# A change to a kernel

A Trainium2 kernel in raw Bass. Each change is traced through the code before it is run; then its result is given, and at the end why.

## The inputs

From the reference program:

~~~python
D_MODEL = 1024
BATCH = 1
SEQ = 512
DEPTH = 1
DEC_BATCH = 8
DEC_SEQ = 1
PAST_LEN = 512
PAGE_SIZE = 128
SSD_HEADS = 16
SSD_HEAD_DIM = 64
SSD_WIDTH = SSD_HEADS * SSD_HEAD_DIM
SSD_GROUPS = 2
SSD_STATE = 128
SSD_CONV = 4
SSD_CONV_DIM = SSD_WIDTH + 2 * SSD_GROUPS * SSD_STATE
SSD_CHUNK = 128
SC_WIDTH = 512
SC_CONV = 3
SB_HEADS = 8
SB_HEAD_DIM = 64
SB_WIDTH = SB_HEADS * SB_HEAD_DIM
SB_BLOCK = 128
SB_BIAS_INIT = -6.0
N_BRANCHES = 3
D_FF = 2816
EPS = 1e-6
IN_SPLITS = (N_BRANCHES * D_MODEL, SSD_WIDTH, SSD_CONV_DIM, SSD_HEADS,
             SC_WIDTH, SC_WIDTH, SC_WIDTH, SB_WIDTH, SB_WIDTH, SB_WIDTH)
IN_COLS = sum(IN_SPLITS)
kernel_name = "hybrid_ssd_shortconv_stickbreaking_macaron_step"
~~~

The reference program's inputs, by name, type and shape:

~~~text
x_prompt: float32 [1, 512, 1024]
x_sample: float32 [8, 1, 1024]
cache_sb_k: float32 [1, 40, 128, 8, 64]
cache_sb_v: float32 [1, 40, 128, 8, 64]
page_table: int32 [8, 4]
state_ssd: float32 [1, 8, 16, 64, 128]
state_ssd_conv: float32 [1, 8, 3, 1536]
state_sc_conv: float32 [1, 8, 2, 512]
ffn1_norm: float32 [1, 1024]
ffn1_w_gate: float32 [1, 1024, 2816]
ffn1_w_up: float32 [1, 1024, 2816]
ffn1_w_down: float32 [1, 2816, 1024]
mix_norm: float32 [1, 1024]
w_in: float32 [1, 1024, 8720]
gate_bias: float32 [1, 3072]
ssd_conv_w: float32 [1, 4, 1536]
ssd_conv_b: float32 [1, 1536]
ssd_dt_bias: float32 [1, 16]
ssd_a_log: float32 [1, 16]
ssd_d: float32 [1, 16]
ssd_norm: float32 [1, 1024]
sc_conv_w: float32 [1, 3, 512]
sb_q_norm: float32 [1, 64]
sb_k_norm: float32 [1, 64]
sb_logit_bias: float32 [1, 8]
w_proj_a: float32 [1, 1024, 1024]
w_proj_b: float32 [1, 512, 1024]
w_proj_c: float32 [1, 512, 1024]
w_out: float32 [1, 1024, 1024]
ffn2_norm: float32 [1, 1024]
ffn2_w_gate: float32 [1, 1024, 2816]
ffn2_w_up: float32 [1, 1024, 2816]
ffn2_w_down: float32 [1, 2816, 1024]
~~~

## The kernel

This version passes the check below. Parts that the changes do not touch are left out, as marked.

~~~python
from contextlib import ExitStack
import concourse.bass as bass
from concourse import mybir
F32 = mybir.dt.float32
F32R = mybir.dt.float32r
I32 = mybir.dt.int32
ALU = mybir.AluOpType
ACT = mybir.ActivationFunctionType
AX_X = mybir.AxisListType.X
ds = bass.ds
P = 128
D = 1024
NP = 512
NS = 8
T = NP + NS
HALF = T // 2
DT = D // P
D_FF = 2816
FT = D_FF // P
EPS = 1e-6
HD = 64
SB_HEADS = 8
SB_T = SB_HEADS * HD // P
PAGES = 4
SSD_HEADS = 16
SSD_T = SSD_HEADS * HD // P
GROUPS = 2
GT = SSD_T // GROUPS
CH = NP // P
XBC_T = SSD_T + 2 * GROUPS
SC_T = 4
# ... lines 32 to 36 left out
COL_SCC = COL_SCB + SC_T * P
COL_SCX = COL_SCC + SC_T * P
COL_Q = COL_SCX + SC_T * P
COL_K = COL_Q + SB_T * P
COL_V = COL_K + SB_T * P
KMAX = 8
STAGES = 4
# ... lines 44 to 50 stand in the diff
GATE_SLOTS = 4
SLOTS = 4
# ... lines 53 to 56 left out
U_GATE, O_GATE = U_ATT + 8 * SB_T, O_ATT + 8 * SB_T
U_SSD, O_SSD = U_GATE + GATES - G_POST, O_GATE + GATES - G_POST
U_POST, O_POST = U_SSD + 3 * SC_T, O_SSD + 3 * SC_T
U_MERGE, O_MERGE = U_POST + G_POST, O_POST + G_POST
# ... lines 61 to 65 left out
SCORE_AT = [0, 512, 1024, 896]
SCORE_W = [512, 384, 256, 128]
# ... lines 68 to 71 left out
        self.sem, self.n = sem, n
    def now(self, i, k=0):
        return self.n * i + (self.n + k + 1)
    def before(self, i, k=0):
# ... lines 76 to 78 left out
        self.eng, self.sem, self.n, self.step = eng, sem, 0, 0
# ... lines 80 to 88 left out
def build(nc, ins, outs):
    ctx = ExitStack()
    with ctx:
        def sb(name, shape, dt=F32):
            return ctx.enter_context(nc.sbuf_tensor(name, shape, dt))
        def sem(name):
            return ctx.enter_context(nc.semaphore(name))
# ... lines 96 to 101 left out
        w_hi = sb("w_hi", [P, SPLITS, KMAX, P], F32R)
        w_lo = sb("w_lo", [P, SPLITS, KMAX, P], F32R)
        rstd = sb("rstd", [P, T])
        sumsq = sb("sumsq", [P, T])
        sq = sb("sq", [P, T])
        silu = sb("silu", [P, T])
        prod = sb("prod", [P, T])
        ones = sb("ones", [P, P])
        ident = sb("ident", [P, P])
        upto = sb("upto", [P, P])
        after = sb("after", [P, P])
# ... lines 113 to 115 left out
        conv_w = sb("conv_w", [P, 5, XBC_T])
# ... lines 117 to 121 left out
        eps = sb("eps", [P, 1])
        one = sb("one", [P, 1])
        table = sb("table", [1, NS * PAGES], I32)
        ps = ctx.enter_context(nc.psum_tensor("ps", [P, 8, 512], F32))
        flat = ps[:, :, :].rearrange("p b c -> p (b c)")
        def plan(at, *tenants):
            made = []
            for name, shape, dt in tenants:
                size = 4
                for n in shape[1:]:
                    size *= n
                made.append(nc.alloc_sbuf_tensor_at(name, shape, dt, offset=arena_at + at))
                at += (size + 31) // 32 * 32
            assert at <= ARENA, (tenants[0][0], at, ARENA)
            return made + [at]
        x, after_x = plan(0, ("x", [P, DT, T], F32))
        hid_hi, hid_lo, _ = plan(after_x, ("hid_hi", [P, FT, T], F32R), ("hid_lo", [P, FT, T], F32R))
# ... lines 139 to 151 stand in the diff
            ("lg", [P, 2, SCORES], F32), ("spl", [P, 2, SCORES], F32), ("strict", [P, P], F32))
        pages, q_row, qb, zd, lgd, spd, end_sample = plan(
            end_branch, ("pages", [P, SLOTS, PAGES, 512], F32), ("q_row", [SB_T * NS, P], F32),
            ("qb", [P, SB_T, NS, P], F32), ("zd", [P, PAGES, NS, SB_HEADS], F32),
            ("lgd", [P, PAGES, NS, SB_HEADS], F32), ("spd", [P, PAGES, NS, SB_HEADS], F32))
        expand, _ = plan(end_sample - 4 * 3 * 256 - 4 * NS * 512, ("expand", [SSD_HEADS, SSD_T, P], F32))
        (bt, ct, dt_tok, la_tok, cs_tok, to_end, ch_dec, cs_t, sprev, scprev, cdec, ctmp, dtda, dtda_t, xdd, bc_row,
# ... lines 159 to 181 left out
        def acc(o):
            return ps[:, 2 * (o % 2):2 * (o % 2) + 2, 0:HALF]
        def halves(ap):
            return ap.rearrange("p (a b) -> p a b", a=2)
# ... lines 186 to 188 left out
        unit_split = sem("unit_split")
        hi_ready = sem("hi_ready")
        unit_done = sem("unit_done")
        acc_read = sem("acc_read")
# ... lines 193 to 205 left out
        out_written = sem("out_written")
# ... lines 207 to 218 left out
        v_turned = signal("v_turned", 1)
        v_tok_ready = signal("v_tok_ready", 1)
# ... lines 221 to 241 left out
        taild_ready = sem("taild_ready")
        wd_raw = sem("wd_raw")
# ... lines 244 to 249 stand in the diff
        cb_ready = sem("cb_ready")
        yc_sampled = sem("yc_sampled")
# ... lines 252 to 255 left out
        prep_d = sem("prep_d")
# ... lines 257 to 259 left out
        zs_ready = sem("zs_ready")
# ... lines 261 to 277 left out
        y_ready = signal("y_ready", 2)
# ... lines 279 to 282 left out
        sample_done = signal("sample_done", 2)
        ysq_ready = sem("ysq_ready")
        ysum_ready = sem("ysum_ready")
        ysum_spread = sem("ysum_spread")
        yroot_ready = sem("yroot_ready")
        yhi_ready = sem("yhi_ready")
        yprod_ready = sem("yprod_ready")
        y_split = sem("y_split")
        gate_landed = [sem(f"gate_landed{b}") for b in range(GATE_SLOTS)]
        gate_open = sem("gate_open")
        b_done = sem("b_done")
# ... lines 294 to 305 left out
        def round_unit(u0, step, kt):
            s, r = u0 % STAGES, u0 % SPLITS
            nc.scalar.wait_ge(w_landed[s], 16 * (u0 // STAGES + 1) + 16 // STAGES * step)
            nc.scalar.wait_ge(unit_done, u0 + 1 + step)
            nc.scalar.activation(w_hi[:, r, 0:kt, :], stage[:, s, 0:kt, :], ACT.Copy).then_inc(hi_ready, 1)
        def rest_unit(u0, step, kt):
            s, r = u0 % STAGES, u0 % SPLITS
            nc.vector.wait_ge(hi_ready, u0 + 1 + step)
            nc.vector.tensor_tensor(w_lo[:, r, 0:kt, :], stage[:, s, 0:kt, :], w_hi[:, r, 0:kt, :].bitcast(F32),
                                    ALU.subtract).then_inc(unit_split, 1)
# ... lines 316 to 462 left out
        def _(act):
# ... lines 464 to 539 left out
            def pass_gate(g, step=0, first=(U_GATE, O_GATE)):
                round_unit(first[0] + g + 1, step, DT)
                keep_gate(first[1] + g, g, step)
# ... lines 543 to 556 left out
            act.wait_ge(prep_d, 2)
            nc.scalar.activation(row_l, row_s, ACT.Ln).then_inc(prep_a, 1)
            act.wait_ge(wd_raw, 1)
            nc.scalar.activation(zd[:, :, :, :], zd[:, :, :, :], ACT.Exp).then_inc(wd_ready, 1)
            pass_gate(G0_PREP + 1)
            act.wait_ge(prep_d, 3)
            nc.scalar.activation(dtda_t[:, 1, :], la_t[:, NP:T], ACT.Exp).then_inc(prep_a, 1)
            pass_gate(G0_PREP + 2)
            act.wait_ge(prep_d, 5)
            nc.scalar.activation(to_end[:, :, :], to_end[:, :, :], ACT.Exp).then_inc(prep_a, 1)
            nc.scalar.activation(ch_dec[:, :, :], flat[:, 7 * 512:7 * 512 + CH * SSD_HEADS].rearrange(
                "p (c h) -> p c h", c=CH), ACT.Exp).then_inc(prep_a, 1)
# ... lines 569 to 583 stand in the diff
                act.wait_ge(cs_spread.sem, cs_spread.now(0, h - 2))
                nc.scalar.activation(head_cs[e], cs_t[:, 0:NP], ACT.Copy, scale=ident[0:SSD_HEADS, h:h + 1]
                                     ).then_inc(head_cs_ready.sem, 1)
            def decays(t, e):
                act.wait_ge(seg_ready.sem, seg_ready.now(0, 2 * t + e))
                nc.scalar.activation(csc[:, e, :], ps[:, (6, 4)[e], :], ACT.Exp).then_inc(ecs_ready.sem, 1)
                nc.scalar.activation(gbuf[:, e, :], gbuf[:, e, :], ACT.Exp).then_inc(decay_ready.sem, 1)
            silus(0)
            act.wait_ge(prep_d, 7)
            for e in range(2):
                pick(0, e)
# ... lines 595 to 619 stand in the diff
                slot = n % GATE_SLOTS
                act.wait_ge(gate_landed[slot], 16 * (n // GATE_SLOTS + 1))
                nc.scalar.activation(gates[:, slot, :], gates[:, slot, :], ACT.Sigmoid, bias=gate_b[:, column:column + 1]
                                     ).then_inc(gate_open, 1)
            for c in range(DT):
# ... lines 625 to 644 stand in the diff
                open_gate(2 * DT + c)
                act.wait_ge(merged, c + 1)
                nc.scalar.activation(m_hi[:, c, :], (prod, silu)[c % 2][:, :], ACT.Copy).then_inc(m_hi_ready, 1)
            for c in range(DT):
                round_unit(U_OUT + c + 1, 0, DT)
# ... lines 650 to 654 left out
        def _(dve):
            link = Chain(dve, dve_step)
            dve.sem_inc(unit_split, STAGES)
# ... lines 658 to 726 left out
            with dve.Fori(0, SB_T) as t:
# ... lines 728 to 760 left out
                take(0, halves(qr[:, :]))
                dve.wait_ge(kv_written, 32 * t + 32)
                take(1, halves(kr[:, :]))
                take(2, halves(vr[:, :]))
                for k, (raw, hat, inv) in enumerate(((qr, qh, sq), (kr, kh, prod))):
                    dve.wait_ge(qk_root.sem, qk_root.now(t, k))
                    nc.vector.scalar_tensor_tensor(hat[:, :], raw[:, :], qk_g[:, k:k + 1], inv[:, :], ALU.mult,
# ... lines 768 to 776 stand in the diff
                softplus(0)
# ... lines 778 to 783 stand in the diff
                scaled(xb[:, ds(3 * t, 1), 3:3 + T].rearrange("p o (a b) -> p (o a) b", a=2), O_ATT + 5
                       ).then_inc(acc_read, 1)
                bias_z(1)
                mask_weights(0)
                rest_unit(U_ATT + 7, up, DT)
                softplus(1)
                wait_unit(dve, U_ATT + 6, up)
                scaled(xb[:, ds(3 * t + 1, 1), 3:3 + T].rearrange("p o (a b) -> p (o a) b", a=2), O_ATT + 6
                       ).then_inc(acc_read, 1)
# ... lines 793 to 796 left out
                scaled(xb[:, ds(3 * t + 2, 1), 3:3 + T].rearrange("p o (a b) -> p (o a) b", a=2), O_ATT + 7
                       ).then_inc(acc_read, 1)
                dve.wait_ge(pv_done.sem, pv_done.now(t, 1))
                nc.vector.tensor_copy(yc[:, ds(t, 1), 0:NP], ps[:, 7:8, :]).then_inc(yc_ready.sem, 1)
            link.end(SB_T)
            dve.wait_ge(q_turned, 1)
            nc.vector.tensor_copy(q_row[:, :], ps[0:SB_T * NS, 4, 0:P]).then_inc(q_row_ready, 1)
            dve.wait_ge(qk_normed.sem, qk_normed.now(SB_T - 1, 1))
# ... lines 805 to 812 stand in the diff
                    dve.wait_ge(kq_ready.sem, kq_ready.now(i, b))
                    nc.vector.tensor_reduce(zd[:, :, ds(SLOTS * i + b, 1), :].rearrange("p g o h -> p (g o) h"),
                                            pages[:, b, :, :].rearrange("p g (h d) -> p g h d", d=HD), AX_X, ALU.add
# ... lines 816 to 821 left out
            R = SSD_HEADS
            nc.vector.tensor_scalar(dt_t[:, :], dt_t[:, :], ssd_rows[:, 0:1], None, ALU.add).then_inc(prep_d, 1)
# ... lines 824 to 844 left out
            nc.vector.tensor_scalar(la_t[:, :], dt_t[:, :], ssd_rows[:, 1:2], -1.0, ALU.mult, ALU.mult
                                    ).then_inc(prep_d, 1)
# ... lines 847 to 850 left out
            nc.vector.tensor_copy(la_tok[:, :, :], ps[:, 5, 0:CH * R].rearrange(tok, c=CH)).then_inc(prep_d, 1)
# ... lines 852 to 854 left out
            nc.vector.tensor_tensor(to_end[:, :, :], ps[:, 7, 0:CH * R].rearrange(tok, c=CH), cs_tok[:, :, :],
                                    ALU.subtract).then_inc(prep_d, 1)
            pass_gate(G0_PREP + 3)
            dve.wait_ge(prep_p, 3)
# ... lines 859 to 877 stand in the diff
            link(nc.vector.tensor_tensor(cdec[:, :, :], sprev[:, :, 0, :], tap(0), ALU.mult))
            for src, k in ((sprev[:, :, 1, :], 1), (sprev[:, :, 2, :], 2), (xb[:, :, 3 + NP:3 + T], 3)):
# ... lines 880 to 886 stand in the diff
            tile_conv(0)
            dve.wait_ge(prep_a, 11)
            link(nc.vector.tensor_tensor(xdd[:, :, :], cdec[:, 0:SSD_T, :], dtda[:, :, 0, :], ALU.mult))
            dve.wait_ge(bc_turned, 1)
            nc.vector.tensor_copy(bc_row[:, :], ps[0:2 * GROUPS * NS, 4, 0:P]).then_inc(bc_row_ready, 1)
            with dve.Fori(0, NS // SLOTS) as i:
# ... lines 893 to 898 left out
            for e in range(2):
                rows = slice(HD * e, HD * e + HD)
                nc.vector.tensor_copy(yc[rows, :, NP:T], pvd[rows, e]).then_inc(yc_sampled, 1)
# ... lines 902 to 905 left out
            for g in range(GROUPS):
                dve.wait_ge(cb_made, g + 1)
                chunks = "p (c l) -> p c l"
                nc.vector.tensor_tensor(cb[:, g, :].rearrange(chunks, c=CH), ps[:, 6 + g, :].rearrange(chunks, c=CH),
                                        upto[:, :].unsqueeze(1).broadcast_to([P, CH, P]), ALU.mult
# ... lines 911 to 916 stand in the diff
                                        ps[:, 4, :].rearrange("p (c h d) -> p c h d", c=CH, h=2),
                                        dt_tok[:, :, 2 * t:2 * t + 2].unsqueeze(3).broadcast_to([P, CH, 2, HD]),
                                        ALU.mult).then_inc(xd_ready.sem, 1)
            def tile_states(t):
# ... lines 921 to 923 left out
                last = nc.vector.tensor_copy(hin[:, 1, :], ps[:, 5, 0:P])
                for c in range(1, CH):
                    link(last)
                    for e in range(2):
                        cols = slice(HD * e, HD * e + HD)
                        last = nc.vector.scalar_tensor_tensor(
# ... lines 930 to 932 left out
            def head_seg(t, e):
                h = 2 * t + e
                dve.wait_ge(cs_spread.sem, cs_spread.now(0, h))
                for c in range(CH):
                    last = nc.vector.tensor_scalar(gbuf[:, e, P * c:P * c + P], ps[:, (6, 4)[e], P * c:P * c + P],
# ... lines 938 to 943 left out
            def tile_y(t):
                x_t = xs[t % 2]
                dve.wait_ge(y_summed.sem, y_summed.now(0, t))
                link(nc.vector.scalar_tensor_tensor(x_t, x_t, ssd_cols[:, 0, t:t + 1], ps[:, 7, :], ALU.mult, ALU.add))
                nc.vector.tensor_tensor(zs[:, t, 0:NP], zs[:, t, 0:NP], x_t, ALU.mult).then_inc(y_ready.sem, 1)
            def sample_outer(t):
                if t % GT == 0:
                    dve.wait_ge(bc_landed, 32 * (t // GT + 1))
                nc.vector.tensor_tensor(stmp[:, :, :], bb[:, :, :],
                                        xdd[:, t, :].unsqueeze(2).broadcast_to([P, NS, P]), ALU.mult
                                        ).then_inc(outer_ready.sem, 1)
            def sample_y(t):
                dve.wait_ge(state_ready.sem, state_ready.now(0, t))
                link(nc.vector.tensor_tensor(stmp[:, :, :], state[:, t % 2, :, :], cbb[:, :, :], ALU.mult))
                link(nc.vector.tensor_reduce(ydec[:, :], stmp[:, :, :], AX_X, ALU.add))
                link(nc.vector.scalar_tensor_tensor(ydec[:, :], cdec[:, t, :], ssd_cols[:, 0, t:t + 1], ydec[:, :],
                                                    ALU.mult, ALU.add))
                nc.vector.tensor_tensor(zs[:, t, NP:T], zs[:, t, NP:T], ydec[:, :], ALU.mult
                                        ).then_inc(sample_done.sem, 1)
            def sc_unit(it, j):
                u, o = U_SSD + 3 * it + j, O_SSD + 3 * it + j
                wait_unit(dve, u)
                if j == 0:
                    scaled(halves(silu[:, :]), o).then_inc(acc_read, 1)
                    wait_output(dve, o)
                    link(nc.vector.tensor_tensor(silu[:, :], silu[:, :], rstd[:, :], ALU.mult))
                elif j == 1:
                    nc.vector.tensor_tensor(halves(scx[:, 2:2 + T]), acc(o), halves(silu[:, :]), ALU.mult
                                            ).then_inc(acc_read, 1)
                    wait_output(dve, o)
                    nc.vector.tensor_copy(sctail[:, it, :], scx[:, NP:2 + T]).then_inc(sc_tail_copied, 1)
                    link(nc.vector.tensor_scalar(prod[:, 0:NP], scx[:, 0:NP], sc_w[:, 0, it:it + 1], None, ALU.mult))
                    for n in range(1, 3):
                        link(nc.vector.scalar_tensor_tensor(prod[:, 0:NP], scx[:, n:n + NP], sc_w[:, n, it:it + 1],
                                                            prod[:, 0:NP], ALU.mult, ALU.add))
                    link(nc.vector.tensor_scalar(prod[:, NP:T], scx[:, 2 + NP:2 + T], sc_w[:, 2, it:it + 1], None,
                                                 ALU.mult))
                    for n in range(2):
                        link(nc.vector.scalar_tensor_tensor(prod[:, NP:T], scprev[:, it, n, :],
                                                            sc_w[:, n, it:it + 1], prod[:, NP:T], ALU.mult, ALU.add))
                    link(nc.vector.tensor_tensor(prod[:, :], prod[:, :], rstd[:, :], ALU.mult))
                else:
                    nc.vector.tensor_tensor(halves(yb[:, it, :]), acc(o), halves(prod[:, :]), ALU.mult
                                            ).then_inc(acc_read, 1)
            for t in range(SSD_T):
                it = t // 2
                u = U_SSD + 3 * it
# ... lines 991 to 1009 stand in the diff
                                        y_hi[:, first:first + tiles, :].bitcast(F32), ALU.subtract).then_inc(y_split, 1)
            post = (U_POST - (GATES - G_POST), O_POST - (GATES - G_POST))
            pass_gate(GATES - 2, first=post)
# ... lines 1013 to 1018 left out
            for c in range(DT):
                rest_unit(U_MERGE + c + 1, 0, DT)
                for n, (done, dst) in enumerate(((b_done, part[:, c, :]), (unit_done, silu[:, :]))):
                    dve.wait_ge(gate_open, 2 * c + n + 1)
                    dve.wait_ge(done, c + 1 if n == 0 else SPLITS + U_MERGE + c + 1)
                    nc.vector.tensor_tensor(halves(dst), acc(O_MERGE + n), halves(gates[:, (2 * c + n) % GATE_SLOTS, :]),
# ... lines 1025 to 1040 stand in the diff
                rest_unit(U_MERGE_A + c + 1, 0, DT)
                dve.wait_ge(gate_open, 2 * DT + c + 1)
# ... lines 1043 to 1045 left out
                nc.vector.tensor_tensor(halves(total[:, :]), acc(O_MERGE_A + c),
                                        halves(gates[:, (2 * DT + c) % GATE_SLOTS, :]), ALU.mult).then_inc(acc_read, 1)
# ... lines 1048 to 1062 left out
        def _(pool):
# ... lines 1064 to 1096 left out
            nc.gpsimd.affine_select(out=e2, in_=e2, compare_op=ALU.is_ge, fill=0.0, base=HD - 1,
                                    pattern=[[-1, SSD_T * P]], channel_multiplier=HD).then_inc(expand_set, 1)
            def state_ap(dram, t):
                return dram[0, :, 2 * t:2 * t + 2].rearrange("b e p n -> (e p) b n")
            def load_state(t):
                k = t % 2
                if t >= 2:
                    pool.wait_ge(state_written[k], 16 * (t // 2))
                    pool.wait_ge(sample_done.sem, sample_done.now(0, t - 2))
                pool.dma_start(state[:, k, :, :], state_ap(ins["state_ssd"], t)).then_inc(state_landed[k], 16)
            def load_bc(g):
                for k, dst in enumerate((bb, cbb)):
                    rows = bc_kept[(GROUPS * k + g) * NS:(GROUPS * k + g + 1) * NS, :]
                    pool.dma_start(dst[:, :, :].rearrange("p b n -> p (b n)"),
# ... lines 1111 to 1126 stand in the diff
                                        xd[:, :, :].rearrange("p c (h d) -> p c h d", h=2),
                                        to_end[:, :, 2 * t:2 * t + 2].unsqueeze(3).broadcast_to([P, CH, 2, HD]),
                                        ALU.mult).then_inc(xde_ready.sem, 1)
                for e in range(2):
                    pool.wait_ge(ecs_ready.sem, ecs_ready.now(0, 2 * t + e))
                    nc.gpsimd.tensor_tensor(csc[:, e, :], csc[:, e, :], ct[:, t // GT, :], ALU.mult
# ... lines 1133 to 1138 stand in the diff
                pool.wait_ge(state_landed[k], 16 * (t // 2 + 1))
                link(nc.gpsimd.tensor_tensor(state[:, k, :, :], state[:, k, :, :],
                                             dtda[:, t, 1, :].unsqueeze(2).broadcast_to([P, NS, P]), ALU.mult))
                pool.wait_ge(outer_ready.sem, outer_ready.now(0, t))
                nc.gpsimd.tensor_tensor(state[:, k, :, :], state[:, k, :, :], stmp[:, :, :], ALU.add
# ... lines 1144 to 1149 stand in the diff
            def load_back(n):
                c = n // 2 if n < 2 * DT else n - 2 * DT
                g = (1 + n % 2) * DT + c if n < 2 * DT else c
                slot = n % GATE_SLOTS
                if n >= GATE_SLOTS:
                    wait_output(pool, O_MERGE + n - GATE_SLOTS)
                pool.dma_start(gates[:, slot, :], gates_kept[:, g, :]).then_inc(gate_landed[slot], 16)
            pool.wait_ge(y_split, 2)
# ... lines 1158 to 1175 stand in the diff
        @block.tensor
        def _(pe):
            def stats(n):
                pe.wait_ge(sumsq_ready, DT * (n + 1))
                for h in range(2):
                    mm = nc.tensor.matmul(ps[:, 4 + h, 0:HALF], ones[:, :], sumsq[:, h * HALF:(h + 1) * HALF],
                                          start=True, stop=True)
                mm.then_inc(stats_ready, 1)
# ... lines 1184 to 1200 left out
            with pe.Fori(0, SB_T) as t:
                def unit(j):
                    multiply_unit(U_ATT + j, 8 * t, O_ATT + j, 8 * t, DT, xg)
# ... lines 1204 to 1213 left out
                def scores(e):
                    pe.wait_ge(qk_normed.sem, qk_normed.now(t, 1))
                    if e:
                        pe.wait_ge(tail_taken.sem, tail_taken.now(t, 0))
                    rows = slice(HD * e, HD * e + HD)
                    for j in range(CH):
                        mm = nc.tensor.matmul(flat[:, 2048 + SCORE_AT[j]:2048 + SCORE_AT[j] + SCORE_W[j]],
                                              kh[rows, P * j:P * j + P], qh[rows, P * j:NP], start=True, stop=True)
                    mm.then_inc(scored.sem, 1)
                def tails(e):
                    pe.wait_ge(sp_ready.sem, sp_ready.now(t, e))
                    for j in range(CH):
                        at = SCORE_AT[j]
                        mm = nc.tensor.matmul(flat[:, 2048 + at:2048 + at + SCORE_W[j]], after[:, :],
                                              spl[:, e, at:at + SCORE_W[j]], start=True, stop=j == CH - 1)
                        for later in range(j + 1, CH):
                            skip = P * (later - j)
                            mm = nc.tensor.matmul(flat[:, 2048 + at + skip:2048 + at + SCORE_W[j]], ones[:, :],
                                                  spl[:, e, SCORE_AT[later]:SCORE_AT[later] + SCORE_W[later]],
                                                  start=False, stop=later == CH - 1)
                    mm.then_inc(tail_summed.sem, 1)
                def values(e):
                    pe.wait_ge(w_ready.sem, w_ready.now(t, e))
                    pe.wait_ge(v_tok_ready.sem, v_tok_ready.now(t))
                    cols = slice(HD * e, HD * e + HD)
                    for j in range(CH):
                        mm = nc.tensor.matmul(ps[cols, 7, P * j:NP], v_tok[:, j, cols],
                                              zb[:, e, SCORE_AT[j]:SCORE_AT[j] + SCORE_W[j]],
                                              start=j == 0, stop=j == CH - 1)
                    mm.then_inc(pv_done.sem, 1)
                unit(0)
                unit(1)
# ... lines 1246 to 1264 stand in the diff
            def gate(g, step=0, first=(U_GATE, O_GATE)):
                multiply_unit(first[0] + g, step, first[1] + g, step, DT, xg)
            nc.tensor.transpose(ps[0:SB_T * NS, 4, 0:P], qdec[:, :, :].rearrange("p t b -> p (t b)"), ident[:, :]
                                ).then_inc(q_turned, 1)
            for g in range(G_PRE):
                gate(g)
# ... lines 1271 to 1276 left out
            for g in range(PAGES):
                for later in range(g, PAGES):
                    mm = nc.tensor.matmul(ps[:, 6, W8 * g:W8 * g + W8], (after if later == g else ones)[:, :],
# ... lines 1280 to 1282 left out
            R = SSD_HEADS
            gate(G0_PREP + 1)
            pe.wait_ge(prep_d, 3)
            for c in range(CH):
                for bank, src in ((4, dt_t), (5, la_t)):
                    mm = nc.tensor.transpose(ps[:, bank, R * c:R * c + R], src[:, P * c:P * c + P], ident[0:R, 0:R])
# ... lines 1289 to 1294 left out
            nc.tensor.matmul(ps[:, 7, 0:CH * R], ones[:, :], lt, start=True, stop=True).then_inc(prep_p, 1)
            gate(G0_PREP + 3)
            pe.wait_ge(prep_d, 5)
# ... lines 1298 to 1301 left out
            for t in range(SSD_T):
                mm = nc.tensor.matmul(ps[:, 5, 2 * NS * t:2 * NS * t + 2 * NS], expand[:, t, :],
                                      dtda_t[:, :, :].rearrange("p k b -> p (k b)"), start=True, stop=True)
            mm.then_inc(prep_p, 1)
            pe.wait_ge(prep_d, 7)
# ... lines 1307 to 1313 stand in the diff
                for b in range(SLOTS):
                    gate(G0_V + b, SLOTS * i)
                    pe.wait_ge(page_landed[b], 64 * i + 64 * (NS // SLOTS + 1))
                    for t in range(SB_T):
                        for g in range(PAGES):
                            mm = nc.tensor.matmul(ps[:, 7, ds(i * (2 * SB_T * SLOTS) + 2 * (SB_T * b + t), 2)],
# ... lines 1320 to 1322 left out
                    mm.then_inc(pvd_done.sem, 1)
            for g in range(GROUPS):
                for c in range(CH):
                    mm = nc.tensor.transpose(ps[:, 4 + g, P * c:P * c + P], bt[:, g, P * c:P * c + P], ident[:, :])
                mm.then_inc(b_turned, 1)
            pe.wait_ge(yc_sampled, 2)
            for g in range(GROUPS):
                for c in range(CH):
                    cols = slice(P * c, P * c + P)
                    mm = nc.tensor.matmul(ps[:, 6 + g, cols], bt[:, g, cols], ct[:, g, cols], start=True, stop=True)
# ... lines 1333 to 1335 left out
            for t in range(SSD_T):
# ... lines 1337 to 1352 left out
                for c in range(CH):
                    mm = nc.tensor.matmul(ps[:, 5, P * c:P * c + P], b_tok[:, t // GT, c, :], xde[:, c, :], start=True,
# ... lines 1355 to 1358 left out
                for e in range(2):
                    pe.wait_ge(g_ready.sem, g_ready.now(0, 2 * t + e))
                    pe.wait_ge(csc_ready.sem, csc_ready.now(0, 2 * t + e))
                    if e == 0:
                        pe.wait_ge(hin_ready.sem, hin_ready.now(0, t))
                        pe.wait_ge(y_ready.sem, y_ready.now(0, t - 1))
                    rows = slice(HD * e, HD * e + HD)
                    for c in range(CH):
                        cols = slice(P * c, P * c + P)
                        nc.tensor.matmul(ps[rows, 7, cols], xd[:, c, rows], gbuf[:, e, cols], start=True, stop=False)
                        mm = nc.tensor.matmul(ps[rows, 7, cols], hin[:, c, rows], csc[:, e, cols], start=False,
                                              stop=True)
# ... lines 1371 to 1400 stand in the diff
                    multiply_unit(U_MERGE_A + c, 2 * i, O_MERGE_A + c, 2 * i, DT,
                                  lambda k: (y_hi[:, k, :], y_lo[:, k, :]))
            pe.wait_ge(m_ready, DT)
            with pe.Fori(0, 2) as i:
# ... lines 1405 to 1458 left out
~~~

## The check

Each version is built for the chip and then run in the instruction-level simulator with its race detector on. The run must end, and the outputs must be finite and agree with the reference within bounds. A version can fail by a data race, a semaphore race, a deadlock, NaN or inf, wrong values, a read of memory that it has not written, or a refusal by the build. The simulator fills memory that was never written with NaN and refuses most reads of bytes that still belong to an earlier tile.

## Change 1, to the kernel above

~~~diff
--- before.py
+++ after.py
@@ -44,7 +44,7 @@
 SPLITS = 2
 DOWN_K = [(0, 8), (8, 7), (15, 7)]
 GATES = 3 * DT
-G_PRE, G_K, G_V, G_POST = 1, NS, NS, 2
+G_PRE, G_K, G_V, G_POST = 2, NS, NS, 2
 G_PREP = GATES - G_PRE - G_K - G_V - G_POST
 G0_PREP = G_PRE + G_K
 G0_V = G0_PREP + G_PREP
@@ -139,13 +139,13 @@
         m_hi, m_lo, y_hi, y_lo, _ = plan(ARENA - 4 * T * 48, ("m_hi", [P, DT, T], F32R), ("m_lo", [P, DT, T], F32R),
                                          ("y_hi", [P, 16, T], F32R), ("y_lo", [P, 16, T], F32R))
         part, _ = plan(ARENA - 4 * T * 40, ("part", [P, DT, T], F32))
-        gates, ysum_b, ysq_b, end_gates = plan(after_x, ("gates", [P, GATE_SLOTS, T], F32), ("ysum_b", [P, T], F32),
-                                         ("ysq_b", [P, T], F32))
+        gates, end_gates = plan(after_x, ("gates", [P, GATE_SLOTS, T], F32))
         assert end_gates <= ARENA - 4 * T * 48
         zs, yc, yb, xb, qdec, dt_t, la_t, end_branch = plan(
             0, ("zs", [P, SSD_T, T], F32), ("yc", [P, SB_T, T], F32), ("yb", [P, SC_T, T], F32),
             ("xb", [P, XBC_T, 3 + T], F32), ("qdec", [P, SB_T, NS], F32), ("dt_t", [SSD_HEADS, T], F32),
             ("la_t", [SSD_HEADS, T], F32))
+        ysq, ysum, _ = plan(4 * T * (SSD_T + SB_T + SC_T), ("ysq", [P, 2, T], F32), ("ysum", [P, GROUPS, T], F32))
         qr, kr, vr, qh, kh, v_tok, zb, lg, spl, strict, _ = plan(
             end_branch, ("qr", [P, T], F32), ("kr", [P, T], F32), ("vr", [P, T], F32), ("qh", [P, T], F32),
             ("kh", [P, T], F32), ("v_tok", [P, CH, P], F32), ("zb", [P, 2, SCORES], F32),
@@ -244,6 +244,7 @@
         wd_ready = sem("wd_ready")
         pvd_done = signal("pvd_done", SLOTS)
         expand_set = sem("expand_set")
+        bc_conved = sem("bc_conved")
         b_turned = sem("b_turned")
         b_tok_ready = sem("b_tok_ready")
         cb_made = sem("cb_made")
@@ -569,15 +570,14 @@
             pass_gate(G0_PREP + 3)
             for k in range(4):
                 part = (bt, ct)[k // 2][:, k % 2, :]
-                act.wait_ge(prep_d, 8 + k)
+                act.wait_ge(bc_conved, k + 1)
                 nc.scalar.activation(part, part, ACT.Silu).then_inc(prep_a, 1)
-            act.wait_ge(prep_d, 12)
+            act.wait_ge(prep_d, 8)
             nc.scalar.activation(cdec[:, :, :], cdec[:, :, :], ACT.Silu).then_inc(prep_a, 1)
-            pass_gate(G0_PREP + 4)
-            assert G_PREP == 5
+            nc.scalar.activation(zs[:, :, :], zs[:, :, :], ACT.Silu).then_inc(zs_ready, 1)
+            assert G_PREP == 4
             def silus(t):
                 act.wait_ge(conv_ready.sem, conv_ready.now(0, t))
-                nc.scalar.activation(zs[:, t, :], zs[:, t, :], ACT.Silu).then_inc(zs_ready, 1)
                 nc.scalar.activation(xs[t % 2], xs[t % 2], ACT.Silu).then_inc(xs_ready.sem, 1)
             def pick(t, e):
                 h = 2 * t + e
@@ -595,25 +595,42 @@
             with act.Fori(0, NS // SLOTS) as i:
                 for b in range(SLOTS):
                     pass_gate(G0_V + b, SLOTS * i)
+            def square_y(t):
+                act.wait_ge(y_ready.sem, y_ready.now(0, t))
+                act.wait_ge(sample_done.sem, sample_done.now(0, t))
+                if t >= 2:
+                    act.wait_ge(ysum_ready, t - 1)
+                nc.scalar.activation(ysq[:, t % 2, :], zs[:, t, :], ACT.Square).then_inc(ysq_ready, 1)
             for t in range(SSD_T):
                 u = U_SSD + 3 * (t // 2)
-                round_unit(u + (1, 2)[t % 2], 0, DT)
                 decays(t, 0)
                 decays(t, 1)
+                if t % 2:
+                    round_unit(u + 2, 0, DT)
                 if t < SSD_T - 1:
                     pick(t + 1, 0)
                     pick(t + 1, 1)
                     silus(t + 1)
-                if t % 2:
-                    round_unit(u + 3, 0, DT)
+                round_unit(u + (1, 3)[t % 2], 0, DT)
+                if t == GT:
+                    act.wait_ge(out_written, 64)
+                if t >= GT:
+                    for n in range(2 * (t - GT), min(2 * (t - GT) + 2, SSD_T - 1)):
+                        square_y(n)
             def split_y(first, src, n, tiles):
                 act.wait_ge(yprod_ready, n + 1)
                 nc.scalar.activation(y_hi[:, first:first + tiles, :], src, ACT.Copy).then_inc(yhi_ready, 1)
             post = (U_POST - (GATES - G_POST), O_POST - (GATES - G_POST))
             pass_gate(GATES - 2, first=post)
+            square_y(SSD_T - 1)
             split_y(8, yb[:, :, :], 0, 4)
             split_y(12, yc[:, :, :], 1, 4)
             pass_gate(GATES - 1, first=post)
+            for g in range(GROUPS):
+                act.wait_ge(ysum_spread, g + 1)
+                link(nc.scalar.activation(halves(ysum[:, g, :]), ps[:, 4 + 2 * g:6 + 2 * g, 0:HALF], ACT.Ln,
+                                          bias=eps[:, 0:1], scale=1.0 / (GT * P)))
+                nc.scalar.activation(ysum[:, g, :], ysum[:, g, :], ACT.Exp, scale=-0.5).then_inc(yroot_ready, 1)
             def open_gate(n):
                 c = n // 2 if n < 2 * DT else n - 2 * DT
                 column = (1 + n % 2) * DT + c if n < 2 * DT else c
@@ -625,20 +642,8 @@
                 round_unit(U_MERGE + c + 1, 0, DT)
                 open_gate(2 * c)
                 open_gate(2 * c + 1)
-                if c < GT:
-                    for g, t in ((0, c), (1, GT + c)):
-                        if c:
-                            act.wait_ge(ysum_ready, 2 * c - 1 + g)
-                        nc.scalar.activation((sq, ysq_b)[g][:, :], zs[:, t, :], ACT.Square).then_inc(ysq_ready, 1)
-                if c == GT:
-                    for g in range(GROUPS):
-                        dst = (sumsq, ysum_b)[g][:, :]
-                        act.wait_ge(ysum_spread, g + 1)
-                        link(nc.scalar.activation(halves(dst), ps[:, 4 + 2 * g:6 + 2 * g, 0:HALF], ACT.Ln,
-                                                  bias=eps[:, 0:1], scale=1.0 / (GT * P)))
-                        nc.scalar.activation(dst, dst, ACT.Exp, scale=-0.5).then_inc(yroot_ready, 1)
-                if c >= DT - GROUPS:
-                    g = c - (DT - GROUPS)
+                if c in (2, 4):
+                    g = c // 2 - 1
                     split_y(GT * g, zs[:, GT * g:GT * g + GT, :], 2 + g, GT)
             for c in range(DT):
                 round_unit(U_MERGE_A + c + 1, 0, DT)
@@ -768,9 +773,6 @@
                                                    ALU.mult).then_inc(qk_normed.sem, 1)
                 dve.wait_ge(qk_normed.sem, qk_normed.now(t, 0))
                 link(nc.vector.tensor_copy(qdec[:, ds(t, 1), :], qh[:, NP:T].unsqueeze(1)))
-                dve.wait_ge(v_turned.sem, v_turned.now(t))
-                nc.vector.tensor_copy(v_tok[:, :, :], ps[:, 7, :].rearrange("p (c d) -> p c d", c=CH)
-                                      ).then_inc(v_tok_ready.sem, 1)
                 take_z(0)
                 bias_z(0)
                 rest_unit(U_ATT + 5, up, DT)
@@ -778,6 +780,9 @@
                 wait_unit(dve, U_ATT + 4, up)
                 scaled(zs[:, ds(2 * t + 1, 1), :].rearrange("p o (a b) -> p (o a) b", a=2), O_ATT + 4
                        ).then_inc(acc_read, 1)
+                dve.wait_ge(v_turned.sem, v_turned.now(t))
+                nc.vector.tensor_copy(v_tok[:, :, :], ps[:, 7, :].rearrange("p (c d) -> p c d", c=CH)
+                                      ).then_inc(v_tok_ready.sem, 1)
                 take_tail(0)
                 rest_unit(U_ATT + 6, up, DT)
                 wait_unit(dve, U_ATT + 5, up)
@@ -805,8 +810,19 @@
             def pass_gate(g, step=0, first=(U_GATE, O_GATE)):
                 rest_unit(first[0] + g + 1, step, DT)
                 take_gate(first[0] + g, first[1] + g, g, step)
+            def conv(dst, t):
+                link(nc.vector.tensor_scalar(dst, xb[:, t, 0:NP], conv_w[:, 0, t:t + 1], conv_w[:, 4, t:t + 1],
+                                             ALU.mult, ALU.add))
+                for k in range(1, 4):
+                    last = nc.vector.scalar_tensor_tensor(dst, xb[:, t, k:k + NP], conv_w[:, k, t:t + 1], dst,
+                                                          ALU.mult, ALU.add)
+                    if k < 3:
+                        link(last)
+                return last
             for g in range(G_PRE):
                 pass_gate(g)
+                for k in range(GROUPS):
+                    conv((bt, ct)[g][:, k, :], SSD_T + GROUPS * g + k).then_inc(bc_conved, 1)
             with dve.Fori(0, NS // SLOTS) as i:
                 for b in range(SLOTS):
                     pass_gate(G_PRE + b, SLOTS * i)
@@ -859,19 +875,6 @@
             nc.vector.tensor_copy(cs_t[:, 0:NP], ps[0:R, 4, :]).then_inc(prep_d, 1)
             nc.vector.tensor_copy(dtda[:, :, :, :], ps[:, 5, 0:SSD_T * 2 * NS].rearrange(
                 "p (t k b) -> p t k b", t=SSD_T, k=2)).then_inc(prep_d, 1)
-            def conv(dst, t):
-                link(nc.vector.tensor_scalar(dst, xb[:, t, 0:NP], conv_w[:, 0, t:t + 1], conv_w[:, 4, t:t + 1],
-                                             ALU.mult, ALU.add))
-                for k in range(1, 4):
-                    last = nc.vector.scalar_tensor_tensor(dst, xb[:, t, k:k + NP], conv_w[:, k, t:t + 1], dst,
-                                                          ALU.mult, ALU.add)
-                    if k < 3:
-                        link(last)
-                return last
-            for k in range(2):
-                conv(bt[:, k, :], SSD_T + k).then_inc(prep_d, 1)
-            for k in range(2):
-                conv(ct[:, k, :], SSD_T + GROUPS + k).then_inc(prep_d, 1)
             dve.wait_ge(conv_in, 32)
             def tap(k):
                 return conv_w[:, k, :].unsqueeze(2).broadcast_to([P, XBC_T, NS])
@@ -880,7 +883,6 @@
                 link(nc.vector.tensor_tensor(ctmp[:, :, :], src, tap(k), ALU.mult))
                 link(nc.vector.tensor_tensor(cdec[:, :, :], cdec[:, :, :], ctmp[:, :, :], ALU.add))
             nc.vector.tensor_tensor(cdec[:, :, :], cdec[:, :, :], tap(4), ALU.add).then_inc(prep_d, 1)
-            pass_gate(G0_PREP + 4)
             def tile_conv(t):
                 dve.wait_ge(y_ready.sem, y_ready.now(0, t - 2))
                 conv(xs[t % 2], t).then_inc(conv_ready.sem, 1)
@@ -911,6 +913,7 @@
                                         ).then_inc(cb_ready, 1)
             dve.wait_ge(cb_ready, GROUPS)
             gates_stored(dve, GATES - G_POST)
+            dve.wait_ge(zs_ready, 1)
             def tile_xd(t):
                 dve.wait_ge(xs_turned.sem, xs_turned.now(0, t))
                 nc.vector.tensor_tensor(xd[:, :, :].rearrange("p c (h d) -> p c h d", h=2),
@@ -991,19 +994,25 @@
                 tile_xd(t)
                 head_seg(t, 0)
                 head_seg(t, 1)
-                rest_unit(u + (1, 2)[t % 2], 0, DT)
+                if t:
+                    tile_y(t - 1)
+                if t and t % 2 == 0:
+                    sc_unit(it - 1, 2)
                 tile_states(t)
                 head_g(t, 0)
                 head_g(t, 1)
-                sample_outer(t)
-                sc_unit(it, (0, 1)[t % 2])
+                if t % 2:
+                    rest_unit(u + 2, 0, DT)
                 if t < SSD_T - 1:
                     tile_conv(t + 1)
-                if t % 2:
-                    rest_unit(u + 3, 0, DT)
-                    sc_unit(it, 2)
-                tile_y(t)
-                sample_y(t)
+                if t:
+                    sample_y(t - 1)
+                sample_outer(t)
+                sc_unit(it, t % 2)
+                rest_unit(u + (1, 3)[t % 2], 0, DT)
+            sc_unit(SC_T - 1, 2)
+            tile_y(SSD_T - 1)
+            sample_y(SSD_T - 1)
             def low_y(first, src, n, tiles):
                 dve.wait_ge(yhi_ready, n + 1)
                 nc.vector.tensor_tensor(y_lo[:, first:first + tiles, :], src,
@@ -1025,16 +1034,15 @@
                                             ALU.mult).then_inc(acc_read, 1)
                 wait_output(dve, O_MERGE + 2 * c + 1)
                 link(nc.vector.tensor_tensor(part[:, c, :], part[:, c, :], silu[:, :], ALU.add))
-                if c >= DT - GROUPS - 1 and c < DT - 1:
-                    g = c - (DT - GROUPS - 1)
+                if c in (1, 3):
+                    g = c // 2
                     dve.wait_ge(yroot_ready, g + 1)
-                    inv = (sumsq, ysum_b)[g]
                     for t in range(GT * g, GT * g + GT):
                         last = nc.vector.scalar_tensor_tensor(zs[:, t, :], zs[:, t, :], ssd_cols[:, 1, t:t + 1],
-                                                              inv[:, :], ALU.mult, ALU.mult)
+                                                              ysum[:, g, :], ALU.mult, ALU.mult)
                     last.then_inc(yprod_ready, 1)
-                if c >= DT - GROUPS:
-                    g = c - (DT - GROUPS)
+                if c in (2, 4):
+                    g = c // 2 - 1
                     low_y(GT * g, zs[:, GT * g:GT * g + GT, :], 2 + g, GT)
             for c in range(DT):
                 total = (prod, silu)[c % 2]
@@ -1111,16 +1119,21 @@
                                    rows.rearrange("b n -> (b n)").partition_broadcast(P)).then_inc(bc_landed, 16)
             pool.wait_ge(bc_row_ready, 1)
             pool.dma_start(bc_kept, bc_row[:, :]).then_inc(bc_row_kept, 16)
+            def add_y(t):
+                total = ysum[:, t // GT, :]
+                pool.wait_ge(ysq_ready, t + 1)
+                if t % GT == 0:
+                    nc.gpsimd.tensor_copy(total, ysq[:, t % 2, :]).then_inc(ysum_ready, 1)
+                else:
+                    pool.wait_ge(ysum_ready, t)
+                    nc.gpsimd.tensor_tensor(total, total, ysq[:, t % 2, :], ALU.add).then_inc(ysum_ready, 1)
             pool.wait_ge(pvd_done.sem, pvd_done.now(NS // SLOTS - 1, SLOTS - 1))
             pool.wait_ge(bc_row_kept, 16)
             load_bc(0)
             load_state(0)
             pool.wait_ge(prep_a, 11)
-            pool.wait_ge(prep_d, 12)
+            pool.wait_ge(prep_d, 8)
             for t in range(SSD_T):
-                if t == GT:
-                    pool.wait_ge(sample_done.sem, sample_done.now(0, t - 1))
-                    load_bc(1)
                 pool.wait_ge(xd_ready.sem, xd_ready.now(0, t))
                 pool.wait_ge(states_ready.sem, states_ready.now(0, t - 1))
                 nc.gpsimd.tensor_tensor(xde[:, :, :].rearrange("p c (h d) -> p c h d", h=2),
@@ -1133,6 +1146,9 @@
                                             ).then_inc(csc_ready.sem, 1)
                 pool.wait_ge(hin_ready.sem, hin_ready.now(0, t))
                 pool.dma_start(outs["ssd_p"][:, P * t:P * t + P], hin[:, CH, :]).then_inc(hfin_written[0], 16)
+                if t == GT:
+                    pool.wait_ge(sample_done.sem, sample_done.now(0, t - 1))
+                    load_bc(1)
                 if t < SSD_T - 1:
                     load_state(t + 1)
                 k = t % 2
@@ -1144,6 +1160,9 @@
                                         ).then_inc(state_ready.sem, 1)
                 pool.wait_ge(state_ready.sem, state_ready.now(0, t))
                 pool.dma_start(state_ap(outs["ssd_s"], t), state[:, k, :, :]).then_inc(state_written[k], 16)
+                if t >= GT:
+                    for n in range(2 * (t - GT), 2 * (t - GT) + 2):
+                        add_y(n)
             pool.wait_ge(hfin_written[0], 16 * SSD_T)
             for k in range(2):
                 pool.wait_ge(state_written[k], 16 * SC_T)
@@ -1158,18 +1177,7 @@
             gates_stored(pool, GATES)
             for n in range(GATE_SLOTS):
                 load_back(n)
-            for c in range(GT):
-                for g in range(GROUPS):
-                    total, src = (sumsq, ysum_b)[g][:, :], (sq, ysq_b)[g][:, :]
-                    pool.wait_ge(ysq_ready, 2 * c + g + 1)
-                    if c == 0:
-                        nc.gpsimd.tensor_copy(total, src).then_inc(ysum_ready, 1)
-                    else:
-                        pool.wait_ge(ysum_ready, 2 * c - 1 + g)
-                        nc.gpsimd.tensor_tensor(total, total, src, ALU.add).then_inc(ysum_ready, 1)
-                for n in range(2):
-                    load_back(GATE_SLOTS + 2 * c + n)
-            for n in range(GATE_SLOTS + 2 * GT, GATES):
+            for n in range(GATE_SLOTS, GATES):
                 load_back(n)
             pool.wait_ge(y_split, 4)
             add_squares(2)
@@ -1246,19 +1254,19 @@
                 head_sums(0, sq)
                 unit(2)
                 head_sums(1, prod)
+                unit(3)
+                scores(0)
+                unit(4)
                 wait_output(pe, O_ATT + 2, 8 * t)
                 pe.wait_ge(qk_root.sem, qk_root.now(t, 1))
                 for c in range(CH):
                     mm = nc.tensor.transpose(ps[:, 7, P * c:P * c + P], vr[:, P * c:P * c + P], ident[:, :])
                 mm.then_inc(v_turned.sem, 1)
-                unit(3)
-                scores(0)
-                unit(4)
                 tails(0)
                 unit(5)
                 scores(1)
+                unit(6)
                 values(0)
-                unit(6)
                 tails(1)
                 unit(7)
                 values(1)
@@ -1307,7 +1315,6 @@
             pe.wait_ge(prep_a, 11)
             nc.tensor.transpose(ps[0:2 * GROUPS * NS, 4, 0:P], cdec[:, SSD_T:XBC_T, :].rearrange("p t b -> p (t b)"),
                                 ident[:, :]).then_inc(bc_turned, 1)
-            gate(G0_PREP + 4)
             pe.wait_ge(wd_ready, 1)
             pe.wait_ge(prep_a, 6)
             with pe.Fori(0, NS // SLOTS) as i:
@@ -1371,30 +1378,27 @@
                 mm.then_inc(y_summed.sem, 1)
             for g in range(GATES - G_POST, GATES):
                 gate(g, first=(U_POST - (GATES - G_POST), O_POST - (GATES - G_POST)))
-            pe.wait_ge(y_split, 2)
-            for part in range(2):
-                with pe.Fori(0, 2) as i:
-                    for c in range(2):
-                        u, o = U_MERGE + 4 * part + c, O_MERGE + 8 * part + 2 * c
-                        r = u % SPLITS
-                        pe.wait_ge(unit_split, STAGES + u + 1 + 2 * i)
-                        for n in range(2):
-                            pe.wait_ge(acc_read, o + n + 1 + 4 * i)
-                            for k in range(4):
-                                for m, (wt, v) in enumerate(((w_hi, y_hi), (w_hi, y_lo), (w_lo, y_hi))):
-                                    for h in range(2):
-                                        mm = nc.tensor.matmul(acc(o + n)[:, h, :], wt[:, r, 4 * n + k, :],
-                                                              v[:, 8 + 4 * n + k, h * HALF:(h + 1) * HALF],
-                                                              start=k == 0 and m == 0, stop=k == 3 and m == 2)
-                            mm.then_inc((b_done, unit_done)[n], 1)
-                if part == 0:
-                    pe.wait_ge(ysum_ready, SSD_T)
-                    for g in range(GROUPS):
-                        for h in range(2):
-                            mm = nc.tensor.matmul(ps[:, 4 + 2 * g + h, 0:HALF], ones[:, :],
-                                                  (sumsq, ysum_b)[g][:, h * HALF:(h + 1) * HALF], start=True,
-                                                  stop=True)
-                        mm.then_inc(ysum_spread, 1)
+            pe.wait_ge(ysum_ready, SSD_T)
+            for g in range(GROUPS):
+                for h in range(2):
+                    mm = nc.tensor.matmul(ps[:, 4 + 2 * g + h, 0:HALF], ones[:, :],
+                                          ysum[:, g, h * HALF:(h + 1) * HALF], start=True, stop=True)
+                mm.then_inc(ysum_spread, 1)
+            with pe.Fori(0, DT // 2) as i:
+                for c in range(2):
+                    u, o = U_MERGE + c, O_MERGE + 2 * c
+                    r = u % SPLITS
+                    pe.wait_ge(unit_split, STAGES + u + 1 + 2 * i)
+                    for n in range(2):
+                        pe.wait_ge(y_split, n + 1)
+                        pe.wait_ge(acc_read, o + n + 1 + 4 * i)
+                        for k in range(4):
+                            for m, (wt, v) in enumerate(((w_hi, y_hi), (w_hi, y_lo), (w_lo, y_hi))):
+                                for h in range(2):
+                                    mm = nc.tensor.matmul(acc(o + n)[:, h, :], wt[:, r, 4 * n + k, :],
+                                                          v[:, 8 + 4 * n + k, h * HALF:(h + 1) * HALF],
+                                                          start=k == 0 and m == 0, stop=k == 3 and m == 2)
+                        mm.then_inc((b_done, unit_done)[n], 1)
             pe.wait_ge(y_split, 4)
             with pe.Fori(0, DT // 2) as i:
                 for c in range(2):
~~~

### Trace

1. Hunks in order.
- `G_PRE` 1→2, so `G_PREP`=4, `G0_PREP`=10, `G0_V`=14.
- `ysum_b`, `ysq_b` dropped; `ysq`, `ysum` [P,2,T] placed over `xb`.
- New semaphore `bc_conved`.
- ACT prep: waits `bc_conved`, `prep_d` 8; one Silu over all `zs`; one gate fewer.
- ACT SSD loop: rounds moved, `square_y`, wait `out_written` 64; Ln/Exp from banks 4-7 into `ysum`.
- ACT merge: `split_y` at c=2,4.
- DVE attention: `v_tok` copy (bank 7) later.
- DVE: `bt`/`ct` convolutions moved into the `G_PRE` loop; one gate fewer; wait `zs_ready`.
- DVE SSD loop: `tile_y`, `sample_y`, `sc_unit(.,2)` one trip later.
- DVE merge: scaling at c=1,3, `low_y` at c=2,4.
- Pool: `add_y`, `prep_d` 8, `load_bc(1)` later, old sums removed.
- PE: `vr` transposes and `values(0)` later; one gate fewer; `ysum` matmuls first, a single merge loop.

2. Aliasing. `zs`, `yc`, `yb` take 16 rows of 2080 bytes, so `ysq` starts at `xb`. `ysq` and `ysum` take 8320 bytes; an `xb` tile is 523·4=2092, and tile 4 begins at 8368. Are tiles 0-3 dead at the first square? `square_y(0)` follows `silus(5)`, which waits `conv_ready` for tile 5; tile 3 was convolved earlier on DVE. Later convolutions read tiles 6, 7 only. The increments of `out_written` are left out. `ysum` lies in rows 18-20. The passing assert (`end_gates` 14 rows) gives ARENA ≥ 62 rows, so `part` starts at row 22 or above; `gates` is rows 8-12. `m_hi` may cover `ysum`, and is written after `merged`, behind the c=3 scaling.

3. Counts. `prep_d` had 7, four convolutions (8-11), `cdec` (12). Now `cdec` is 8, matching ACT and Pool; PE waits 7. `prep_a` still reaches 11. Gates: 2+8+4+8+2=24, and `G0_PREP + 4` is removed on ACT, DVE and PE alike. With the new `G0_PREP` it would be gate 14, the first of the V loop.

4. Early convolutions. Tiles 8, 9 are read after `pass_gate(0)`, tiles 10, 11 after `pass_gate(1)`. DVE wrote 9, 10, 11 as outputs `O_ATT+5,6,7` of t=3. The Trainium skill, "VectorE: DVE Perf Modes", warns that a same-engine read after write needs a semaphore or an intervening op. The printed merge loop waits `acc_read` ≥ o+1 for `acc(o)`, a two-deep accumulator, so output o waits for the read of o−2. Gate 0 then follows the writer of tile 10, gate 1 that of tile 11, and DVE takes each gate before its convolutions. `multiply_unit`, `take_gate`, the offset of `bt`/`ct` and the writer of `xb[:, :, 0:3]` are left out. ACT waits `bc_conved` k+1 in the order bt0, bt1, ct0, ct1, the order of the increments.

5. `zs` Silu. It follows `prep_d` 8, long after the DVE writes. `dve.wait_ge(zs_ready, 1)` precedes every `tile_y`, and there is one increment.

6. Attention. PE: unit 3, scores(0), unit 4, transposes, tails(0). DVE waits `v_turned` after unit 4 and before `take_tail(0)`: same order. Scores span flat 2048-3327, banks 4-6; bank 7 is apart. The `yc` copy of trip t−1 precedes output 2, which the transposes await. `unit(6)` needs `rest_unit(U_ATT+6)` and output 4, both ahead of `mask_weights(0)`; `values(0)` keeps its `v_tok_ready` wait. No cycle forms.

7. SSD hazards. `tile_xd(t)` and `head_seg(t)` now overwrite `xd`, `gbuf` before `tile_y(t-1)`. They wait `xs_turned(t)` and `cs_spread`, PE work of trip t, behind the y matmuls of t−1; the Trainium skill, "TensorE: Matmul & The Clock Gate", states that matmuls start and end in program order. PE's bank 7 writes wait `y_ready(t-1)`. `tile_conv(t+1)` waits the same value, raised earlier in trip t. `stmp`: `sample_y(t-1)` waits `state_ready(t-1)` (Pool's read), its reduce is linked, then `sample_outer(t)` writes. `prod` lives from `sc_unit(it,1)` to the next even trip; the printed calls between do not name it. `load_bc(1)` waits `sample_done(3)`, raised in DVE trip 4 after `tile_states(4)`, whose `xde` Pool has by then issued; `sample_outer(4)` waits `bc_landed` 64.

8. Unit order. ACT and DVE both go u+1 (end of even t), u+2, u+3 (odd t); outputs are read as 0, 1, 2 per `it`. `rest_unit(u+2)` now follows `tile_states(t)` and `head_g`. That would lock only if PE multiplied u+2 before its state matmuls; PE's unit calls are left out. Placed before the y matmuls, it needs nothing from them.

9. Squares. t=4: n=0,1; t=5: 2,3; t=6: 4,5; t=7: 6; then 7 after gate 22. `square_y(n)` waits `ysum_ready` ≥ n−1, meaning `add_y(n-2)` has read the slot. `add_y(n)` waits `ysq_ready` n+1 and, for sums, `ysum_ready` n. Cycles? Square 3 needs `add_y(1)`, the end of Pool trip 4, which needs DVE trip 4. Square 5 needs `sample_y(5)` in DVE trip 6, which needs Pool's `xde(6)`, after `add_y(3)`, from ACT trip 5. Square 6 needs DVE trip 7, after `add_y(5)`, from ACT trip 6. Square 7 needs `state_ready(7)`, raised before `add_y(6)`. Each need points to an earlier trip. All Pool operands are in SBUF.

10. Spread. PE writes banks 4-7 after `ysum_ready` 8. The chain `tile_y(7)` → `y_ready` → `square_y(7)` → `add_y(7)` covers DVE's last reads of banks 4-7, and ACT's `decays(7)` precede that square. ACT reads banks 4,5 while PE writes 6,7: different banks. Ln overwrites `ysum[:, g]` after `ysum_spread` g+1. Group g sums tiles 4g to 4g+3, as the scale 1/(GT·P) expects.

11. Merge. `yroot_ready` comes from ACT before its merge loop. DVE c=1 raises `yprod_ready` 3; ACT c=2 (g=0) waits 3; DVE c=2 waits `yhi_ready` 3; c=3,4 repeat with 4. ACT's `open_gate(4)`, `open_gate(5)` need outputs 0, 1 read, done at DVE c=0. PE n=0 reads `yb` halves after `y_split` 1, n=1 after 2; counters advance 2 and 4 per trip over four trips, the earlier sequence. `y_split` still reaches 4.

12. Weighing. No printed line gives a race, cycle or count mismatch. What stays open rests on omitted lines: the increments behind `out_written` 64, PE's unit placement, the offset of `bt`. The riskiest new access is the first write of `ysq` over `xb`, closed by the `conv_ready` wait in `silus(5)` and `act.wait_ge(out_written, 64)`. The version is expected to pass.

Verdict before the run: it passes the check (chance of passing: 62 in 100).

### Result

The version passed the check.

## Why change 1 passed

A near version deadlocked:

~~~text
DeadlockException: Deadlock detected!
simulate(): machine quiescent with 6 timeline(s) still parked — deadlock:
  Core 0: DVE waits for PE, PE waits for PL, PL waits for DVE.
  The program has branches, so an instruction said to be still to come may never run.
  Core 0: DVE is stuck at I-3468 (EventSemaphore, just before kernel.py:927): states_ready (Sem185) is 6 and must be >= 7. PE I-7724 (Matmult, kernel.py:1361) would add 1, but comes 4 instructions after I-7720, where PE is stuck; 3 more instructions would add to it.
[cut]
~~~

From that version to this one:

~~~diff
--- before.py
+++ after.py
@@ -1135,7 +1135,4 @@
             pool.wait_ge(prep_d, 8)
             for t in range(SSD_T):
-                if t == GT:
-                    pool.wait_ge(sample_done.sem, sample_done.now(0, t - 1))
-                    load_bc(1)
                 pool.wait_ge(xd_ready.sem, xd_ready.now(0, t))
                 pool.wait_ge(states_ready.sem, states_ready.now(0, t - 1))
@@ -1150,4 +1147,7 @@
                 pool.wait_ge(hin_ready.sem, hin_ready.now(0, t))
                 pool.dma_start(outs["ssd_p"][:, P * t:P * t + P], hin[:, CH, :]).then_inc(hfin_written[0], 16)
+                if t == GT:
+                    pool.wait_ge(sample_done.sem, sample_done.now(0, t - 1))
+                    load_bc(1)
                 if t < SSD_T - 1:
                     load_state(t + 1)
~~~

The change moved DVE's `sample_y(t - 1)` into trip t, behind `tile_states(t)`. `sample_done` for tile 3 is therefore raised only in DVE trip 4, and Pool's wait for it before `load_bc(1)` had to move too.

In the near version `pool.wait_ge(sample_done.sem, sample_done.now(0, t - 1))` still opened trip `t == GT` (4), ahead of the `xde` product. DVE in `tile_states(4)` waited `states_ready`, PE's state matmuls read `xde[:, c, :]` and likely waited `xde_ready` (that wait is left out), and Pool waited for `sample_y(3)`, which DVE had not reached. The message gives this cycle: "DVE waits for PE, PE waits for PL, PL waits for DVE". With n=2, `now(0, 4)` is 7, the value the message demands; the n of `states_ready` is not printed.

The passing version puts the wait after Pool's `xde`, `csc` and `hin_ready` steps, none of which needs `sample_y(3)`. It still keeps `load_bc(1)` from overwriting `cbb` under `sample_y(3)`, and `sample_outer(4)` waits `bc_landed` 64. The rule comes from the code and the message: a wait must not precede, on its own queue, work that its increment depends on. In the kernel before the change `sample_y(t)` ended trip t, which made the wait at the top safe. Nothing was run on a chip.

The trace in hindsight. Step 7 decided it: it placed `sample_done(3)` in DVE trip 4 after `tile_states(4)`, with `xde` already issued by Pool. Step 12 named `ysq` over `xb` as the riskiest access; the near version broke at `load_bc(1)` instead.

Step 9 is loosely worded in "Each need points to an earlier trip": square 3, in ACT trip 5, needs `y_ready` and `sample_done` of tile 3 from DVE trip 4, but square 5 in ACT trip 6 needs DVE trip 6, the same trip. The chain from there ends at ACT trip 5, as the step says, so no cycle forms and the step holds.

Steps 2, 4, 7 and 8 rested on left-out lines: `out_written`, `multiply_unit`, `xs_turned`, `cs_spread`, PE's unit order. The pass settles these for the simulator only.

To carry over. When a raw Bass change delays an incrementing step by one loop trip, find every wait on that semaphore on the other engines. Check that each such wait now stands after the work on its own queue that the delayed step depends on.
